# A change to a kernel

A Trainium2 kernel in raw Bass. Each change is traced through the code before it is run; then its result is given, and at the end why.

## The inputs

From the reference program:

~~~python
D_MODEL = 1024
BATCH = 1
SEQ = 512
DEPTH = 2
N_CONV_LAYERS = DEPTH // 2
N_ATTN_LAYERS = DEPTH - N_CONV_LAYERS
CONV_WIDTH = 31
WINDOW_DILATIONS = ((128, 1), (512, 4), (2048, 16))
N_GROUPS = len(WINDOW_DILATIONS)
HEADS_PER_GROUP = 8
HEAD_DIM = 128
GROUP_WIDTH = HEADS_PER_GROUP * HEAD_DIM
Q_WIDTH = N_GROUPS * GROUP_WIDTH
ATTN_OUT_WIDTH = HEADS_PER_GROUP * HEAD_DIM
ATTN_BLOCK = 128
ROPE_THETA = 500000.0
ROT_DIM = HEAD_DIM // 4
NEG_INF = -1e30
N_EXPERTS = 64
TOP_K = 8
EXPERT_DIM = 256
SHARED_DIM = 256
ROUTED_SCALE = 2.5
MOE_ROWS = 128
DEEPNORM_ALPHA = (2.0 * DEPTH) ** 0.25
DEEPNORM_BETA = (8.0 * DEPTH) ** -0.25
LN_EPS = 1e-5
kernel_name = "yoco_conformer_dilated_attn_moe"
_drawn_inputs = setup_inputs
def setup_inputs(seed: int = 0) -> dict:
    key = jax.random.key(seed)
    ks = iter(jax.random.split(key, 32))
    f32 = jnp.float32
    def nrm(shape, scale):
        return jax.random.normal(next(ks), shape, f32) * scale
    D = D_MODEL
    nA, nB = N_CONV_LAYERS, N_ATTN_LAYERS
    return {
        "x": nrm((BATCH, SEQ, D), 1.0),
        "positions": jnp.broadcast_to(jnp.arange(SEQ, dtype=jnp.int32), (BATCH, SEQ)),
        "ln1_g": 1.0 + nrm((DEPTH, D), 0.02),
        "ln1_b": nrm((DEPTH, D), 0.02),
        "ln2_g": 1.0 + nrm((DEPTH, D), 0.02),
        "ln2_b": nrm((DEPTH, D), 0.02),
        "conv_w_in": nrm((nA, D, 2 * D), D ** -0.5),
        "conv_b_in": nrm((nA, 2 * D), 0.02),
        "conv_w_dw": nrm((nA, CONV_WIDTH, D), CONV_WIDTH ** -0.5),
        "conv_b_dw": nrm((nA, D), 0.02),
        "conv_ln_g": 1.0 + nrm((nA, D), 0.02),
        "conv_ln_b": nrm((nA, D), 0.02),
        "conv_w_out": nrm((nA, D, D), D ** -0.5 * DEEPNORM_BETA),
        "conv_b_out": nrm((nA, D), 0.02),
        "w_kv": nrm((D, 2 * Q_WIDTH), D ** -0.5),
        "attn_w_q": nrm((nB, D, Q_WIDTH), D ** -0.5),
        "attn_w_o": nrm((nB, ATTN_OUT_WIDTH, D), ATTN_OUT_WIDTH ** -0.5 * DEEPNORM_BETA),
        "router_w": nrm((DEPTH, D, N_EXPERTS), D ** -0.5),
        "router_bias": nrm((DEPTH, N_EXPERTS), 0.01),
        "exp_w_gate": nrm((DEPTH, N_EXPERTS, D, EXPERT_DIM), D ** -0.5),
        "exp_w_up": nrm((DEPTH, N_EXPERTS, D, EXPERT_DIM), D ** -0.5),
        "exp_w_down": nrm((DEPTH, N_EXPERTS, EXPERT_DIM, D), EXPERT_DIM ** -0.5 * DEEPNORM_BETA),
        "sh_w_gate": nrm((DEPTH, D, SHARED_DIM), D ** -0.5),
        "sh_w_up": nrm((DEPTH, D, SHARED_DIM), D ** -0.5),
        "sh_w_down": nrm((DEPTH, SHARED_DIM, D), SHARED_DIM ** -0.5 * DEEPNORM_BETA),
    }
def setup_inputs(seed=0):
    import zlib
    import numpy as np
    out = dict(_drawn_inputs(seed))
    spreads = {}
    factors = {'conv_ln_b': 2.699, 'conv_b_in': 2.946, 'conv_ln_g': 2.91}
    for name, (base, spread) in spreads.items():
        noise = np.random.default_rng([zlib.crc32(name.encode()), seed]).standard_normal(out[name].shape)
        drawn = base * np.exp(spread * noise) if base else spread * noise
        out[name] = __import__('jax').numpy.asarray(drawn.astype(out[name].dtype))
    for name, factor in factors.items():
        out[name] = (out[name] * factor).astype(out[name].dtype)
    return out
~~~

## The kernel

This version passes the check below. Parts that the changes do not touch are left out, as marked.

~~~python
from contextlib import ExitStack
import numpy as np
import concourse.bass as bass
from concourse import mybir
# ... lines 5 to 10 stand in the diff
P = 128
D = 1024
KT = D // P
T = 512
NT = T // P
TAPS = 31
HEADS = 8
QW = 3 * D
E = 64
F = 256
TOPK = 8
OVER = 32
NB = E + OVER
CH = 2048
# ... lines 25 to 33 left out
def build(nc, x, positions, ln1_g, ln1_b, ln2_g, ln2_b, conv_w_in, conv_b_in, conv_w_dw, conv_b_dw,
          conv_ln_g, conv_ln_b, conv_w_out, conv_b_out, w_kv, attn_w_q, attn_w_o, router_w, router_bias,
          exp_w_gate, exp_w_up, exp_w_down, sh_w_gate, sh_w_up, sh_w_down, inv_freq, out):
    xrows = nc.dram_tensor("xrows", [T, D], F32, kind="Internal").ap()
    acc = nc.dram_tensor("acc", [T + P, D], F32, kind="Internal").ap()
    etab = nc.dram_tensor("etab", [2, NB], I32, kind="Internal").ap()
    stat_ex = nc.dram_tensor("stat_ex", [2, T, 2 * HEADS], F32, kind="Internal").ap()
    ctx = ExitStack()
    with ctx:
        def sb(name, shape, dt=F32):
# ... lines 44 to 53 stand in the diff
        inv_d = sb("inv_d", [P, P])
        iota_f = sb("iota_f", [P, P])
        mask_near = sb("mask_near", [P, 256])
        mask_first = sb("mask_first", [P, 256])
        mask_far = sb("mask_far", [P, 256])
        imod = sb("imod", [P, P], I32)
        RW = sb("RW", [P, 2, KT, E])
        RB = sb("RB", [P, 2, E])
        LNG = sb("LNG", [P, D])
        LNB = sb("LNB", [P, D])
        cosT = sb("cosT", [32, T])
        sinT = sb("sinT", [32, T])
# ... lines 66 to 68 left out
        IDX = sb("IDX", [P, NB], U32)
        GTAB = sb("GTAB", [P, NB])
        IDXG = sb("IDXG", [P, 2], U32)
        IDXS = sb("IDXS", [P, 2], U32)
        base1 = sb("base1", [P, E])
        over_c = sb("over_c", [P, E])
        erow = sb("erow", [1, NB], I32)
# ... lines 76 to 84 left out
        extra = sb("extra", [1, 1], I32)
        etmp = sb("etmp", [32, 2], I32)
# ... lines 87 to 89 left out
        s8i = sb("s8i", [P, NT * 8], I32)
        b8i = sb("b8i", [P, NT * 8], I32)
        p8i = sb("p8i", [P, NT * 8], I32)
# ... lines 93 to 96 left out
        cnt = sb("cnt", [E, 4])
        cntB = sb("cntB", [E, P])
        obs = sb("obs", [P, E + 1])
        tabf = sb("tabf", [P, NB])
        delta = sb("delta", [P, E])
        statN = sb("statN", [P, 2, NT, 2 * HEADS])
        statP = sb("statP", [P, 2, NT, 2 * HEADS])
# ... lines 104 to 109 stand in the diff
            if len(shape) == 2:
                return ap.rearrange("p (a b) -> p a b", a=shape[0])
            if len(shape) == 3:
                return ap.rearrange("p (a b c) -> p a b c", a=shape[0], b=shape[1])
            return ap
        HALO = TAPS - 1
        HP = big(0, KT, HALO + T)
        Y = big(4352, KT, T)
        SG = big(8448, 2, T)
        SQ = big(9472, 2, T)
        RS = big(10496, T)
        DWR = BIG[0:TAPS, 11008:11008 + D]
        ROT = BIG[0:32, 16384:16384 + 4 * T].rearrange("p (a b) -> p a b", a=4)
        POSI = BIG[0:32, 18432:18432 + T]
        BOUT = big(15360, D)
        V = BIG[:, 0:12288].rearrange("p (g n c) -> p g n c", g=3, n=NT)
        O0 = big(12288, NT, D)
        XTP = big(12288, KT, T)
        O12 = big(0, NT, D)
        QT = big(16384, 2, 2, T)
        KTT = big(18432, 2, 2, T)
        PR = big(20480, NT, 256)
        PRT = big(21504, 8, P)
        RT = BIG[0:32, 22528:22528 + 2 * T].rearrange("p (a b) -> p a b", a=2)
        OT = big(4096, HEADS, T)
        SC, BI, BR, MK, GS, GT, SLM = (big(256 * i, NT, E) for i in range(7))
        EQ = BIG[:, 2048:4096].rearrange("p (n j e) -> p n j e", n=NT, j=8)
        EG = BIG[:, 4096:6144].rearrange("p (n j e) -> p n j e", n=NT, j=8)
        PJ = big(6144, 4, P)
        RR = big(6656, 4, 2 * NB)
        SLs = big(7424, 2, F)
        UPs = big(7936, 2, F)
        HSs = big(8448, 2, F)
        HTs = big(8960, 2, F)
# ... lines 144 to 150 stand in the diff
        HTm = big(20736, 2, F)
        s_vec, s_posd, s_zero, s_etab0 = sem("vec_loaded"), sem("pos_loaded"), sem("zeros_stored"), sem("etab_head")
        s_xin = [sem(f"x_loaded{n}") for n in range(NT)]
# ... lines 154 to 164 left out
        s_mu, s_yc, s_sq, s_vm = sem("mean_ready"), sem("centred"), sem("squared"), sem("variance_steps")
        s_std, s_t, s_z = sem("conv_std"), sem("conv_normed"), sem("conv_silu")
        s_mix = [sem(f"mix{i}_product") for i in range(2)]
# ... lines 168 to 179 stand in the diff
        s_et = [sem(f"etab_stored{i}") for i in range(2)]
        s_sgu = [sem(f"shared_gate_up{i}") for i in range(2)]
        s_ssl = [sem(f"shared_silu{i}") for i in range(2)]
# ... lines 183 to 187 left out
        s_ax = [sem(f"acc_tile{i}") for i in range(2)]
        s_acc = [[sem(f"acc_stored{i}_{k}") for k in range(2)] for i in range(2)]
        s_xg0 = [sem(f"gather_cleared{i}") for i in range(2)]
# ... lines 191 to 197 stand in the diff
        s_ht = [sem(f"hidden_transposed{i}") for i in range(2)]
        s_he = [sem(f"hidden_T_copied{i}") for i in range(2)]
# ... lines 200 to 202 left out
        s_scat = [sem(f"scattered{i}") for i in range(2)]
# ... lines 204 to 211 left out
        s_ic = [sem(f"indices_copied{i}") for i in range(2)]
        s_go = [sem(f"indirect_dmas_released{i}") for i in range(2)]
# ... lines 214 to 219 left out
        def wide(src, c):
            return src[:, c * F:(c + 1) * F].rearrange("(k p) n -> p k n", p=P)
# ... lines 222 to 268 left out
        def _(sp):
            def load_chunk(i):
# ... lines 271 to 273 left out
                sp.dma_start(W[:, slot, :].rearrange("p (k n) -> p k n", k=k), src).then_inc(s_w[slot], 16)
            def ln_vectors(r):
# ... lines 276 to 278 left out
                sp.dma_start(LNG[:, :], g[r // 2:r // 2 + 1, :].broadcast_to([P, D])).then_inc(s_gb, 16)
                sp.dma_start(LNB[:, :], b[r // 2:r // 2 + 1, :].broadcast_to([P, D])).then_inc(s_gb, 16)
            def store_xrows(l):
                for n in range(NT):
                    sp.wait_ge(s_norm, 2 * NT * l + n + 1)
                    sp.dma_start(xrows[n * P:(n + 1) * P, :], X[:, n, :]).then_inc(s_xr[l], 16)
            def moe(l):
                freed = freed_first if l == 0 else freed_last
                def load(slot, e):
                    s, c = slot // 3, slot % 3
                    if c < 2:
                        src = (exp_w_gate, exp_w_up)[c][l, bass.ds(e, 1)].rearrange("e (k p) n -> p (e k) n", p=P)
                        dst = W[:, slot, :].rearrange("p (k n) -> p k n", k=KT)
                    else:
                        src = exp_w_down[l, bass.ds(e, 1)].rearrange("e (k p) n -> p (e k) n", p=P)
                        dst = W[:, slot, :].rearrange("p (k n) -> p k n", k=2)
                    sp.dma_start(dst, src).then_inc(s_mw[l][slot], 16)
                for slot in (3, 4, 5, 0, 1, 2):
                    sp.wait_ge(*freed[slot])
                    load(slot, slot // 3)
                for n in range(NT):
                    sp.wait_ge(s_ax[l], n + 1)
                    sp.dma_start(acc[n * P:(n + 1) * P, :], AXB[:, n % 2, :]).then_inc(s_acc[l][n % 2], 16)
                sp.wait_ge(s_tab[l], 2)
                sp.dma_start(etab[l, E:NB].rearrange("(a b) -> a b", b=1), etmp[:, 1:2]).then_inc(s_et[l], 16)
                sp.wait_ge(s_et[l], 16)
# ... lines 305 to 313 stand in the diff
                    load(3 * s + 2, e)
                load_gate_up(2, 0)
                with sp.Fori(0, n - 2) as it:
                    load_gate_up(it * 2 + 3, 1)
                    load_down(it * 2 + 2, 0)
                    load_gate_up(it * 2 + 4, 0)
                    load_down(it * 2 + 3, 1)
# ... lines 321 to 323 left out
                for t in range(NT):
                    if t == 0:
                        sp.wait_ge(s_scat[l], n * 32)
                    sp.dma_start(X[:, t, :], acc[t * P:(t + 1) * P, :]).then_inc(s_back[l], 16)
                return n
            for row, (v, k) in enumerate(((conv_b_in, 16), (conv_b_dw, 8), (conv_ln_g, 8), (conv_ln_b, 8))):
# ... lines 330 to 332 left out
            for n in range(NT):
                sp.dma_start(X[:, n, :], x[0, n * P:(n + 1) * P, :]).then_inc(s_xin[n], 16)
            load_chunk(0)
            load_chunk(1)
            sp.dma_start(POSI.bitcast(I32), positions.broadcast_to([32, T])).then_inc(s_posd, 16)
# ... lines 338 to 340 left out
            sp.dma_start(BOUT, conv_b_out.broadcast_to([P, D])).then_inc(s_gb, 16)
# ... lines 342 to 346 left out
            sp.dma_start(acc[T:T + P, :], XG[:, 0, :]).then_inc(s_zero, 16)
# ... lines 348 to 372 left out
            for n in range(NT):
                sp.wait_ge(s_norm, 3 * NT + n + 1)
                sp.dma_start(out[0, n * P:(n + 1) * P, :], X[:, n, :]).then_inc(s_out, 16)
# ... lines 376 to 378 left out
        def _(pool):
# ... lines 380 to 401 left out
            pool.affine_select(out=ident[:, :], in_=ident[:, :], compare_op=ALU.not_equal, fill=1.0, base=0,
                               pattern=[[-1, P]], channel_multiplier=1)
            pool.affine_select(out=before[:, :], in_=ones[:, :], compare_op=ALU.is_gt, fill=0.0, base=0,
# ... lines 405 to 421 left out
            def moe(l):
                pool.wait_ge(s_norm, 2 * NT * l + NT)
                pool.wait_ge(s_zero, 16)
                link(pool.memset(XG[:, 0:2, :], 0.0))
                for n in range(NT):
# ... lines 427 to 429 left out
                    pool.tensor_tensor(HSs[:, n % 2, :], SLs[:, n % 2, :], UPs[:, n % 2, :], ALU.mult).then_inc(s_sh[l], 1)
                    if n >= 1:
                        mix_in(l, n - 1)
                mix_in(l, NT - 1)
                pool.wait_ge(s_tab[l], 2)
# ... lines 435 to 446 stand in the diff
                    pool.wait_ge(s_yv[l], b + 1)
# ... lines 448 to 470 stand in the diff
                link(pool.tensor_scalar(AXB[:, n % 2, :], X[:, n, :], ALPHA, None, ALU.mult))
                pool.wait_ge(s_sye[l], 2 * n + 2)
                pool.tensor_tensor(AXB[:, n % 2, :], AXB[:, n % 2, :], YS[:, n % 2, :], ALU.add).then_inc(s_ax[l], 1)
# ... lines 474 to 476 left out
            for k in range(KT):
                pool.tensor_copy(XTP[:, k, :].rearrange("p (j i) -> p j i", j=NT),
                                 XT[:, k, :].rearrange("p (i j) -> p j i", j=NT)).then_inc(s_xtp, 1)
            moe(1)
        @block.scalar
        def _(act):
            A = nc.scalar.activation
            def xt_low(q):
                n = q % NT
                act.wait_ge(s_xps, q + 1)
                A(XT[:, 0:4, n * P:(n + 1) * P], PS[:, 4 + 2 * (n % 2), :].rearrange("p (k t) -> p k t", k=4),
                  ACT.Copy).then_inc(s_xta, 1)
            def norm_round(r):
                for n in range(NT):
                    act.wait_ge(s_nvar, NT * r + n + 1)
                    A(std1[:, :], mv[:, 1:2], ACT.Sqrt, bias=eps[:, :]).then_inc(s_nstd, 1)
                    if r < 3:
                        if n >= 1:
                            xt_low(NT * (r + 1) + n - 1)
                if r < 3:
# ... lines 497 to 504 stand in the diff
                        if n >= 2:
                            act.wait_ge(s_sh[l], n - 1)
                        A(SLs[:, n % 2, :], PS[:, 4 + n % 2, 0:F], ACT.Silu).then_inc(s_ssl[l], 1)
                        A(UPs[:, n % 2, :], PS[:, 4 + n % 2, F:2 * F], ACT.Copy).then_inc(s_ssl[l], 1)
                    if n >= 1:
# ... lines 510 to 513 left out
                        A(HTs[:, m % 2, :], PS[:, 6, 0:F], ACT.Copy).then_inc(s_she[l], 1)
                        for h in range(2):
                            act.wait_ge(s_sy[l], 2 * m + h + 1)
                            if m >= 2 and h == 0:
                                act.wait_ge(s_ax[l], m - 1)
# ... lines 519 to 527 stand in the diff
                def out_low(b, s):
                    act.wait_ge(s_yd[l], b + 1)
# ... lines 530 to 552 stand in the diff
            for n in range(NT):
                xt_low(n)
            act.wait_ge(s_vev, 2)
            for j in range(KT):
# ... lines 557 to 559 left out
                A(SG[:, j % 2, :], PS[:, 2 + j % 2, :], ACT.Sigmoid, bias=vecT[:, 8 + j:9 + j]).then_inc(s_sg, 1)
            act.wait_ge(s_ang, 3)
            A(sinT[:, :], ROT[:, 0, :], ACT.Sin).then_inc(s_trig, 1)
            A(cosT[:, :], ROT[:, 1, :], ACT.Sin).then_inc(s_trig, 1)
            for j in range(KT):
# ... lines 565 to 567 left out
                A(SQ[:, j % 2, :], Y[:, j, :], ACT.Square).then_inc(s_sq, 1)
            act.wait_ge(s_vm, KT)
            A(RS, PS[:, 5, :], ACT.Sqrt, bias=eps[:, :]).then_inc(s_std, 1)
            for j in range(KT):
                act.wait_ge(s_t, j + 1)
                A(Y[:, j, :], Y[:, j, :], ACT.Silu, scale=vecT[:, 24 + j:25 + j], bias=vecT[:, 32 + j:33 + j]).then_inc(s_z, 1)
# ... lines 574 to 576 left out
            for c in range(3 * 2 * NT):
                if c % 2 == 0:
                    act.wait_ge(s_v, c + 1)
                    g, hf, n = c // 8, (c // 4) % 2, c % 4
                    A(V[:, g, n, hf * 512:(hf + 1) * 512], PS[:, c % 4, :], ACT.Copy).then_inc(s_ve, 1)
            def qk_copy(i, g, par, item):
                for w, dst in enumerate((QT, KTT)):
                    act.wait_ge(s_qk, 2 * i + w + 1)
                    o = dst[:, par, item, :]
                    if g == 0:
                        A(o, PS[:, w, :], ACT.Copy).then_inc(s_qke, 1)
                    else:
                        A(o.rearrange("p (j i) -> p j i", j=NT), PS[:, w, :].rearrange("p (i j) -> p j i", j=NT),
                          ACT.Copy).then_inc(s_qke, 1)
# ... lines 591 to 599 left out
            def probs_T(u):
                act.wait_ge(s_pt, u + 1)
                A(PRT[:, 0:4, :], PS[:, 4, :].rearrange("p (k t) -> p k t", k=4), ACT.Copy).then_inc(s_pte, 1)
                A(PRT[:, 4:8, :], PS[:, 5, :].rearrange("p (k t) -> p k t", k=4), ACT.Copy).then_inc(s_pte, 1)
# ... lines 604 to 616 left out
            for d in range(2):
                act.wait_ge(s_dve_w, 2 * d + 2)
                for k in range(2):
                    A(wt[:, d, k, :, :], wt[:, d, k, :, :], ACT.Exp).then_inc(s_wexp, 1)
# ... lines 621 to 624 left out
        def _(dve):
# ... lines 626 to 631 left out
            def xt_high(q):
                n = q % NT
                dve.wait_ge(s_xps, q + 1)
                v.tensor_copy(XT[:, 4:8, n * P:(n + 1) * P],
                              PS[:, 5 + 2 * (n % 2), :].rearrange("p (k t) -> p k t", k=4)).then_inc(s_xtv, 1)
            def norm_round(r):
                dve.wait_ge(s_gb, 16 + 32 * (r + 1))
                for n in range(NT):
                    if r % 2 == 0:
# ... lines 641 to 643 left out
                        link(v.scalar_tensor_tensor(X[:, n, :].rearrange("p (a b) -> p a b", a=2),
                                                    X[:, n, :].rearrange("p (a b) -> p a b", a=2), ALPHA,
                                                    PS[:, b:b + 2, :], ALU.mult, ALU.add))
                        if l == 0:
                            link(v.tensor_tensor(X[:, n, :], X[:, n, :], BOUT, ALU.add))
                    elif n == 0:
                        dve.wait_ge(s_back[r // 2], 16 * NT)
                    for h in range(2):
                        last = v.bn_stats(bns[:, h, :], X[:, n, h * 512:(h + 1) * 512])
# ... lines 653 to 656 left out
                    link(v.tensor_scalar(X[:, n, :], X[:, n, :], mv[:, 0:1], rstd1[:, :], ALU.subtract, ALU.mult))
                    link(v.tensor_tensor(X[:, n, :], X[:, n, :], LNG[:, :], ALU.mult))
                    v.tensor_tensor(X[:, n, :], X[:, n, :], LNB[:, :], ALU.add).then_inc(s_norm, 1)
                    if r < 3 and n >= 1:
                        xt_high(NT * (r + 1) + n - 1)
                if r < 3:
                    xt_high(NT * (r + 1) + NT - 1)
# ... lines 664 to 670 stand in the diff
                    last = v.max(m8[:, n, :], BI[:, n, :])
                link(last)
# ... lines 673 to 680 stand in the diff
                link(v.tensor_scalar(grec[:, :], grec[:, :], ROUTED_SCALE, None, ALU.mult))
                link(v.tensor_tensor(GT, GS, grec[:, :].unsqueeze(2).broadcast_to([P, NT, E]), ALU.mult))
                dve.wait_ge(s_pos[l], 2)
                for k in range(3):
                    last = v.tensor_scalar(cnt[:, k:k + 1], PS[0:E, 2, 0:1], float(P * (k + 1)), None, ALU.is_gt)
# ... lines 686 to 693 stand in the diff
                link(v.scalar_tensor_tensor(SLM, pos, float(P), delta[:, :].unsqueeze(1).broadcast_to([P, NT, E]),
                                            ALU.is_ge, ALU.mult))
                link(v.tensor_tensor(SLM, SLM, pos, ALU.add))
                link(v.tensor_tensor(SLM, SLM, base1[:, :].unsqueeze(1).broadcast_to([P, NT, E]), ALU.add))
                link(v.tensor_tensor(SLM, SLM, MK, ALU.mult))
# ... lines 699 to 705 left out
                for n in range(NT):
                    last = v.tensor_tensor(EG[:, n], EQ[:, n], GT[:, n:n + 1, :].broadcast_to([P, 8, E]), ALU.mult)
                link(last)
                link(v.tensor_reduce(g8[:, :, :], EG, AXX, ALU.add))
                s8f = s8[:, :, :].rearrange("p n j -> p (n j)")
                link(v.tensor_scalar(s8i[:, :], s8f, -1.0, None, ALU.add))
# ... lines 712 to 715 left out
                for i in range(NT * 8):
# ... lines 717 to 719 left out
                    v.tensor_scalar(RR[:, i % 4, 0:NB], iota_f[:, 0:NB], b8[:, i:i + 1], pcol[:, 2 + i // 8:3 + i // 8],
                                    ALU.is_equal, ALU.mult)
                    v.tensor_scalar(RR[:, i % 4, NB:2 * NB], iota_f[:, 0:NB], b8[:, i:i + 1],
                                    g8[:, i // 8, i % 8:i % 8 + 1], ALU.is_equal, ALU.mult).then_inc(s_pj[l], 1)
                v.tensor_scalar(tabf[0:32, 0:E], obs[0:32, 1:E + 1], pcol[0:32, 0:1], 0.0,
                                ALU.is_le, ALU.add, accum_out=small[0:32, 0:1])
                link(v.tensor_scalar(small[0:1, 1:2], obs[0:1, E:E + 1], 1.0, None, ALU.add))
                link(v.tensor_scalar(small[0:1, 2:3], small[0:1, 1:2], 0.0, None, ALU.add))
                link(v.tensor_scalar(etmp[:, 1:2], small[0:32, 0:1], float(E - 1), None, ALU.min))
                link(v.tensor_scalar(etmp[0:1, 0:1], small[0:1, 2:3], 0.0, None, ALU.add))
                v.tensor_scalar(extra[0:1, 0:1], etmp[0:1, 0:1], 1, None, ALU.logical_shift_right).then_inc(s_tab[l], 1)
                dve.wait_ge(s_tb[l], NT * 8)
                link(v.tensor_scalar(tabf[:, :], PS[:, 0, 256:256 + NB], 0.0, pcol[:, 1:2],
                                     ALU.is_equal, ALU.mult))
                link(v.tensor_tensor(tabf[:, :], tabf[:, :], PS[:, 0, 256:256 + NB], ALU.add))
                link(v.tensor_copy(GTAB[:, :], PS[:, 0, 256 + NB:256 + 2 * NB]))
                v.tensor_scalar(IDX[:, :], tabf[:, :], -1.0, None, ALU.add).then_inc(s_tab[l], 1)
            def moe(l):
# ... lines 738 to 743 stand in the diff
                        dve.wait_ge(s_ht[l], b - 1)
                    v.scalar_tensor_tensor(Hm[:, s, :], SLm[:, s, :], GTAB[:, bass.ds(b, 1)], PS[:, 3 + s, F:2 * F],
                                           ALU.mult, ALU.mult).then_inc(s_hd[l], 1)
                def hidden_T(b, s):
                    dve.wait_ge(s_ht[l], b + 1)
                    v.tensor_copy(HTm[:, s, :], PS[:, 2, 0:F]).then_inc(s_he[l], 1)
                def out_high(b, s):
                    dve.wait_ge(s_yd[l], b + 1)
                    if not (isinstance(b, int) and b < 2):
                        dve.wait_ge(s_scat[l], (b - 1) * 16)
# ... lines 754 to 764 stand in the diff
                    step(it * 2, 0, True)
                    step(it * 2 + 1, 1, True)
                step(n * 2 - 2, 0, False)
                step(n * 2 - 1, 1, False)
# ... lines 769 to 772 left out
            v.tensor_scalar(mask_far[:, P:256], imod[:, :], 0.0, NEG, ALU.not_equal, ALU.mult).then_inc(s_ang, 1)
            dve.wait_ge(s_posd, 32)
            link(v.tensor_copy(ROT[:, 2, :], POSI.bitcast(I32)))
            link(v.tensor_scalar(ROT[:, 2, :], ROT[:, 2, :], invf[:, :], None, ALU.mult))
            link(v.tensor_scalar(ROT[:, 3, :], ROT[:, 2, :], float(1.0 / (2.0 * np.pi)), None, ALU.mult))
            link(v.tensor_scalar(ROT[:, 3, :], ROT[:, 3, :], MAGIC, None, ALU.add))
            link(v.tensor_scalar(ROT[:, 3, :], ROT[:, 3, :], MAGIC, None, ALU.subtract))
            for c in TWO_PI:
                link(v.scalar_tensor_tensor(ROT[:, 2, :], ROT[:, 3, :], -c, ROT[:, 2, :], ALU.mult, ALU.add))
            v.tensor_scalar(ROT[:, 0, :], ROT[:, 2, :], -PI_LO, PI_LO, ALU.max, ALU.min).then_inc(s_ang, 1)
            link(v.tensor_scalar(ROT[:, 1, :], ROT[:, 2, :], float(np.pi / 2), None, ALU.add))
            link(v.tensor_scalar(ROT[:, 3, :], ROT[:, 1, :], float(np.pi), float(-2.0 * np.pi), ALU.is_gt, ALU.mult))
            link(v.tensor_tensor(ROT[:, 1, :], ROT[:, 1, :], ROT[:, 3, :], ALU.add))
# ... lines 786 to 788 left out
            for j in range(KT):
                dve.wait_ge(s_sg, j + 1)
                v.scalar_tensor_tensor(HP[:, j, HALO:], PS[:, j % 2, :], vecT[:, j:j + 1], SG[:, j % 2, :],
                                       ALU.add, ALU.mult).then_inc(s_h, 1)
                dve.wait_ge(s_h, j + 1)
                link(v.tensor_scalar(Y[:, j, :], HP[:, j, 0:T], dwT[:, j, 0:1], vecT[:, 16 + j:17 + j], ALU.mult, ALU.add))
                for w in range(1, TAPS):
                    ins = v.scalar_tensor_tensor(Y[:, j, :], HP[:, j, w:w + T], dwT[:, j, w:w + 1], Y[:, j, :],
# ... lines 797 to 802 left out
            for j in range(KT):
                v.tensor_tensor(Y[:, j, :], Y[:, j, :], PS[:, 4, :], ALU.subtract).then_inc(s_yc, 1)
            dve.wait_ge(s_std, 1)
            link(v.reciprocal(RS, RS))
            for j in range(KT):
                dve.wait_ge(s_sq, KT)
                v.tensor_tensor(Y[:, j, :], Y[:, j, :], RS, ALU.mult).then_inc(s_t, 1)
# ... lines 810 to 819 left out
            def rotate(i, g, par, item):
                swap = list(range(16, 32)) + list(range(16))
                for w, dst in enumerate((QT, KTT)):
# ... lines 823 to 839 left out
                    v.tensor_tensor(src, RT[:, 0, :], RT[:, 1, :], ALU.add).then_inc(s_rot, 1)
            def row_max(u):
# ... lines 842 to 852 left out
                v.tensor_scalar(st[:, :, h], mx[:, :], -QSCALE, None, ALU.mult).then_inc(s_m, 1)
# ... lines 854 to 870 left out
            for d, st in enumerate((statN, statP)):
                link(v.tensor_tensor(wt[:, d, 2], st[:, 0, :, 0:HEADS], st[:, 1, :, 0:HEADS], ALU.min))
                for k in range(2):
                    v.tensor_tensor(wt[:, d, k], wt[:, d, 2], st[:, k, :, 0:HEADS], ALU.subtract).then_inc(s_dve_w, 1)
# ... lines 875 to 882 left out
            for d, o in enumerate((O0, O12)):
                for n in range(NT):
                    on = o[:, n, :].rearrange("p (h c) -> p h c", h=HEADS)
                    v.tensor_tensor(on, on, wt[:, d, 3, n, :].unsqueeze(2).broadcast_to([P, HEADS, P]),
                                    ALU.mult).then_inc(s_wts, 1)
            for c in range(2 * NT):
                d, n = c // NT, c % NT
                for hf in range(2):
# ... lines 891 to 894 left out
                    else:
# ... lines 896 to 898 left out
                        v.tensor_tensor(dst, dst, src, ALU.add).then_inc(s_ote, 1)
# ... lines 900 to 903 left out
        def _(pe):
            mm = nc.tensor.matmul
            def x_T(q):
# ... lines 907 to 914 left out
                for k in range(KT):
                    last = nc.tensor.transpose(PS[:, 4 + 2 * (n % 2) + k // 4, (k % 4) * P:(k % 4 + 1) * P],
                                               X[:, n, k * P:(k + 1) * P], ident[:, :])
                last.then_inc(s_xps, 1)
            def out_proj(l, lhs, key):
                for c in range(4):
                    landed(pe, (key, c))
                for n in range(NT):
                    if n >= 2:
                        pe.wait_ge(s_norm, 2 * NT * l + n - 1)
                    for h in range(2):
                        for k in range(KT):
                            last = mm(PS[:, 2 * (n % 2) + h, :].rearrange("p (a b) -> p a b", a=2),
                                      lhs[:, k, n * P:(n + 1) * P], pair((key, 2 * h), k), start=(k == 0), stop=(k == KT - 1))
                    last.then_inc(s_mix[l], 1)
            def moe(l):
                pe.wait_ge(s_xta, NT * (2 * l + 2))
                pe.wait_ge(s_xtv, NT * (2 * l + 2))
                pe.wait_ge(s_rw, 64)
                for n in range(NT):
# ... lines 935 to 941 stand in the diff
                        landed(pe, ("su", l))
                    if n >= 2:
                        pe.wait_ge(s_ssl[l], 2 * (n - 1))
                    for k in range(KT):
                        last = mm(PS[:, 4 + n % 2, :].rearrange("p (a b) -> p a b", a=2), XT[:, k, n * P:(n + 1) * P],
                                  pair(("sg", l), k), start=(k == 0), stop=(k == KT - 1))
                    last.then_inc(s_sgu[l], 1)
                def sh_down(n):
# ... lines 950 to 959 left out
                    for h in range(2):
                        if n >= 1:
                            pe.wait_ge(s_sye[l], 2 * (n - 1) + h + 1)
                        for k in range(2):
                            last = mm(PS[:, 7 if h == 0 else 3, :], HTs[:, n % 2, k * P:(k + 1) * P],
                                      wd[:, k, h * 512:(h + 1) * 512], start=(k == 0), stop=(k == 1))
# ... lines 966 to 972 stand in the diff
                    last = mm(PS[:, 1, n * E:(n + 1) * E], before[:, :], MK[:, n, :], start=(n == 0), stop=True)
                last.then_inc(s_pos[l], 1)
                for n in range(NT):
                    last = mm(PS[0:E, 2, 0:2], MK[:, n, :], ones[:, 0:2], start=(n == 0), stop=(n == NT - 1))
# ... lines 977 to 985 stand in the diff
                sh_down(3)
                for i in range(NT * 8):
                    pe.wait_ge(s_pj[l], i + 1)
                    mm(PS[:, 0, 256:256 + 2 * NB], PJ[:, i % 4, :], RR[:, i % 4, :], start=(i == 0),
# ... lines 990 to 992 left out
                n = pe.value_load(extra[0:1, 0:1], min_val=0, max_val=OVER // 2) + E // 2
                def rows_T(b, s, it):
                    pe.wait_ge(s_ga[l][s], it * 16 + 16)
# ... lines 996 to 1015 stand in the diff
                    if not (isinstance(b, int) and b == 0):
                        pe.wait_ge(s_he[l], b)
# ... lines 1018 to 1020 left out
                def down_proj(b, s, it):
                    pe.wait_ge(s_he[l], b + 1)
                    pe.wait_ge(s_mw[l][3 * s + 2], it * 16 + 16)
                    if not (isinstance(b, int) and b == 0):
                        pe.wait_ge(s_ya[l], b)
                        pe.wait_ge(s_yv[l], b)
                    wd = W[:, 3 * s + 2, :].rearrange("p (k n) -> p k n", k=2)
                    for h in range(2):
                        for k in range(2):
                            last = mm(PS[:, 5 + h, :], HTm[:, s, k * P:(k + 1) * P], wd[:, k, h * 512:(h + 1) * 512],
                                      start=(k == 0), stop=(k == 1))
# ... lines 1032 to 1046 stand in the diff
                    step(it * 2, 0, it, True)
                    step(it * 2 + 1, 1, it, True)
                step(n * 2 - 2, 0, n - 1, False)
                step(n * 2 - 1, 1, n - 1, False)
# ... lines 1051 to 1061 left out
            for j in range(KT):
# ... lines 1063 to 1068 left out
                for key, bank in (("a", j % 2), ("g", 2 + j % 2)):
                    for k in range(KT):
                        last = mm(PS[:, bank, :], chunk((key, m))[:, k, c:c + P], XT[:, k, :], start=(k == 0), stop=(k == KT - 1))
                last.then_inc(s_ag, 1)
            for j in range(KT):
                pe.wait_ge(s_y, j + 1)
                last = mm(PS[:, 4, :], inv_d[:, :], Y[:, j, :], start=(j == 0), stop=(j == KT - 1))
            last.then_inc(s_mu, 1)
            for j in range(KT):
                pe.wait_ge(s_sq, j + 1)
                mm(PS[:, 5, :], inv_d[:, :], SQ[:, j % 2, :], start=(j == 0), stop=(j == KT - 1)).then_inc(s_vm, 1)
# ... lines 1080 to 1198 left out
~~~

## The check

Each version is built for the chip and then run in the instruction-level simulator with its race detector on. The run must end, and the outputs must be finite and agree with the reference within bounds. A version can fail by a data race, a semaphore race, a deadlock, NaN or inf, wrong values, a read of memory that it has not written, or a refusal by the build. The simulator fills memory that was never written with NaN and refuses most reads of bytes that still belong to an earlier tile.

## Change 1, to the kernel above

~~~diff
--- before.py
+++ after.py
@@ -5,6 +5,7 @@
 F32 = mybir.dt.float32
 I32 = mybir.dt.int32
 U32 = mybir.dt.uint32
+F32R = mybir.dt.float32r
 ALU = mybir.AluOpType
 ACT = mybir.ActivationFunctionType
 AXX = mybir.AxisListType.X
@@ -44,10 +45,7 @@
             return ctx.enter_context(nc.sbuf_tensor(name, shape, dt))
         def sem(name):
             return ctx.enter_context(nc.semaphore(name))
-        X = sb("X", [P, NT, D])
-        XT = sb("XT", [P, KT, T])
         W = sb("W", [P, SLOTS, CH])
-        BIG = sb("BIG", [P, 23552])
         ident = sb("ident", [P, P])
         before = sb("before", [P, P])
         ones = sb("ones", [P, P])
@@ -104,6 +102,18 @@
         wt = sb("wt", [P, 2, 4, NT, HEADS])
         mx = sb("mx", [P, NT])
         PS = ctx.enter_context(nc.psum_tensor("PS", [P, 8, 512], F32))
+        with ExitStack() as layout:
+            def sb1(name, shape, dt=F32):
+                return layout.enter_context(nc.sbuf_tensor(name, shape, dt))
+            X = sb1("X", [P, NT, D])
+            XT = sb1("XT", [P, KT, T])
+            BIG = sb1("BIG", [P, 23552])
+        WL = [sb(f"WL{i}", [P, 2, CH], F32R) for i in range(2)]
+        WH = sb("WH", [P, 2, 2, CH], F32R)
+        XL = sb("XL", [P, 2, D], F32R)
+        sb("between", [P, 15616 - 10240])
+        XH = sb("XH", [P, 2, D], F32R)
+        sb("behind", [P, 23552 - 17664])
         def big(at, *shape):
             n = int(np.prod(shape))
             ap = BIG[:, at:at + n]
@@ -144,7 +154,6 @@
         YS = big(9472, 2, D)
         AXB = big(11520, 2, D)
         XG = big(13568, 2, D)
-        XGT = big(15616, 2, KT, P)
         YB = big(17664, 2, D)
         SLm = big(19712, 2, F)
         Hm = big(20224, 2, F)
@@ -168,12 +177,12 @@
         s_res = sem("residual_added")
         s_nvar, s_nstd, s_norm = sem("norm_variance"), sem("norm_std"), sem("norm_out")
         s_xr = [sem(f"xrows_stored{i}") for i in range(2)]
-        s_rt = [sem(f"router_logits{i}") for i in range(2)]
-        s_sc = [sem(f"router_scores{i}") for i in range(2)]
-        s_mk = [sem(f"router_mask{i}") for i in range(2)]
+        s_rt = sem("router_logits")
+        s_sc = sem("router_scores")
+        s_mk = sem("router_mask")
         s_pos = [sem(f"ranks_ready{i}") for i in range(2)]
-        s_cb = [sem(f"counts_spread{i}") for i in range(2)]
-        s_ob = [sem(f"overflow_bases{i}") for i in range(2)]
+        s_cb = sem("counts_spread")
+        s_ob = sem("overflow_bases")
         s_pj = [sem(f"onehots{i}") for i in range(2)]
         s_tb = [sem(f"table_steps{i}") for i in range(2)]
         s_tab = [sem(f"tables_ready{i}") for i in range(2)]
@@ -191,7 +200,10 @@
         s_mw = [[sem(f"expert_w{i}_{k}") for k in range(SLOTS)] for i in range(2)]
         s_ga = [[sem(f"gathered{i}_{k}") for k in range(2)] for i in range(2)]
         s_tx = [sem(f"gather_transposed{i}") for i in range(2)]
-        s_te = [sem(f"gather_T_copied{i}") for i in range(2)]
+        s_xh = [sem(f"rows_high{i}") for i in range(2)]
+        s_xl = [sem(f"rows_low{i}") for i in range(2)]
+        s_wh = [sem(f"weights_high{i}") for i in range(2)]
+        s_wl = [sem(f"weights_low{i}") for i in range(2)]
         s_gu = [sem(f"gate_up{i}") for i in range(2)]
         s_sl = [sem(f"expert_silu{i}") for i in range(2)]
         s_hd = [sem(f"expert_hidden{i}") for i in range(2)]
@@ -305,9 +317,9 @@
                 n = sp.value_load(extra[0:1, 0:1], min_val=0, max_val=OVER // 2) + E // 2
                 def load_gate_up(b, s):
                     e = sp.value_load(etab[l:l + 1, bass.ds(b, 1)], min_val=0, max_val=E - 1)
-                    sp.wait_ge(s_gu[l], b - 1)
-                    load(3 * s, e)
-                    load(3 * s + 1, e)
+                    for c in range(2):
+                        sp.wait_ge(s_wl[l], b * 2 - 3 + c)
+                        load(3 * s + c, e)
                 def load_down(b, s):
                     e = sp.value_load(etab[l:l + 1, bass.ds(b, 1)], min_val=0, max_val=E - 1)
                     sp.wait_ge(s_yd[l], b - 1)
@@ -435,12 +447,28 @@
                 pool.wait_ge(s_xr[l], 16 * NT)
                 n = pool.value_load(extra[0:1, 0:1], min_val=0, max_val=OVER // 2) + E // 2
                 def gather(b, s):
+                    used64 = pool.value_load(IDX[64:65, bass.ds(b, 1)].bitcast(I32), min_val=0, max_val=T + P)
+                    used96 = pool.value_load(IDX[96:97, bass.ds(b, 1)].bitcast(I32), min_val=0, max_val=T + P)
                     pool.tensor_copy(IDXG[:, s:s + 1], IDX[:, bass.ds(b, 1)]).then_inc(s_ic[l], 1)
-                    pool.wait_ge(s_ic[l], b + 1 if isinstance(b, int) and b < 2 else b * 2 - 1)
+                    pool.wait_ge(s_ic[l], b + 1 if isinstance(b, int) and b < 3 else b * 2 - 2)
                     pool.sem_inc(s_go[l], 1)
-                    pool.indirect_dma_start(XG[:, s, :], None, xrows, bass.IndirectOffsetOnAxis(IDXG[:, s:s + 1], axis=0),
-                                            bounds_check=T - 1, oob_is_err=False).then_inc(s_ga[l][s], 16)
+                    def rows(r):
+                        pool.indirect_dma_start(XG[0:r, s, :], None, xrows,
+                                                bass.IndirectOffsetOnAxis(IDXG[0:r, s:s + 1], axis=0),
+                                                bounds_check=T - 1, oob_is_err=False).then_inc(s_ga[l][s], 16)
+                    by_size(used64, used96, rows)
+                def by_size(used64, used96, rows):
+                    with pool.If(used64 < T):
+                        with pool.If(used96 < T):
+                            rows(P)
+                        with pool.Else():
+                            rows(96)
+                        pool.sem_inc(s_go[l], 1)
+                    with pool.Else():
+                        rows(64)
                 def scatter(b, s, copies):
+                    used64 = pool.value_load(IDX[64:65, bass.ds(b, 1)].bitcast(I32), min_val=0, max_val=T + P)
+                    used96 = pool.value_load(IDX[96:97, bass.ds(b, 1)].bitcast(I32), min_val=0, max_val=T + P)
                     pool.tensor_copy(IDXS[:, s:s + 1], IDX[:, bass.ds(b, 1)]).then_inc(s_ic[l], 1)
                     pool.wait_ge(s_ic[l], copies)
                     pool.wait_ge(s_ya[l], b + 1)
@@ -448,23 +476,28 @@
                     if not (isinstance(b, int) and b == 0):
                         pool.wait_ge(s_scat[l], b * 16)
                     pool.sem_inc(s_go[l], 1)
-                    pool.indirect_dma_start(acc, bass.IndirectOffsetOnAxis(IDXS[:, s:s + 1], axis=0), YB[:, s, :], None,
-                                            compute_op=ALU.add).then_inc(s_scat[l], 16)
+                    def rows(r):
+                        pool.indirect_dma_start(acc, bass.IndirectOffsetOnAxis(IDXS[0:r, s:s + 1], axis=0), YB[0:r, s, :],
+                                                None, compute_op=ALU.add).then_inc(s_scat[l], 16)
+                    by_size(used64, used96, rows)
                 gather(0, 0)
                 gather(1, 1)
+                pool.wait_ge(s_tx[l], 1)
+                gather(2, 0)
                 for k in range(2):
                     pool.wait_ge(s_acc[l][k], 16 * NT // 2)
                 def step(b, s):
-                    pool.wait_ge(s_tx[l], b + 1)
-                    gather(b + 2, s)
-                    scatter(b, s, b * 2 + 4)
+                    pool.wait_ge(s_tx[l], b + 2)
+                    gather(b + 3, 1 - s)
+                    scatter(b, s, b * 2 + 5)
                 step(0, 0)
                 step(1, 1)
-                with pool.Fori(1, n - 1) as it:
+                with pool.Fori(1, n - 2) as it:
                     step(it * 2, 0)
                     step(it * 2 + 1, 1)
-                scatter(n * 2 - 2, 0, n * 4 - 1)
-                scatter(n * 2 - 1, 1, n * 4)
+                step(n * 2 - 4, 0)
+                for k in range(3):
+                    scatter(n * 2 - 3 + k, (1 + k) % 2, n * 4 - 2 + k)
             def mix_in(l, n):
                 if n >= 2:
                     pool.wait_ge(s_acc[l][n % 2], 16 * (n // 2))
@@ -497,8 +530,8 @@
                     xt_low(NT * (r + 1) + NT - 1)
             def moe(l):
                 act.wait_ge(s_norm, 2 * NT * l + NT)
-                act.wait_ge(s_rt[l], 1)
-                A(SC, PS[:, 0, 0:256].rearrange("p (n e) -> p n e", n=NT), ACT.Sigmoid).then_inc(s_sc[l], 1)
+                act.wait_ge(s_rt, l + 1)
+                A(SC, PS[:, 0, 0:256].rearrange("p (n e) -> p n e", n=NT), ACT.Sigmoid).then_inc(s_sc, 1)
                 for n in range(NT + 1):
                     if n < NT:
                         act.wait_ge(s_sgu[l], n + 1)
@@ -519,9 +552,15 @@
                             A(YS[:, m % 2, h * 512:(h + 1) * 512], PS[:, 7 if h == 0 else 3, :], ACT.Copy).then_inc(s_sye[l], 1)
                 act.wait_ge(s_tab[l], 2)
                 n = act.value_load(extra[0:1, 0:1], min_val=0, max_val=OVER // 2) + E // 2
-                def gather_T(b, s):
+                act.wait_ge(s_ax[l], NT)
+                act.wait_ge(s_xr[l], 16 * NT)
+                def rows_high(b, s):
                     act.wait_ge(s_tx[l], b + 1)
-                    A(XGT[:, s, :, :], PS[:, 0:2, :].rearrange("p a (k t) -> p (a k) t", k=4), ACT.Copy).then_inc(s_te[l], 1)
+                    A(XH[:, s, :], PS[:, 0:2, :].rearrange("p a t -> p (a t)"), ACT.Copy).then_inc(s_xh[l], 1)
+                def weights_high(b, s, it):
+                    for c in range(2):
+                        act.wait_ge(s_mw[l][3 * s + c], it * 16 + 16)
+                        A(WH[:, s, c, :], W[:, 3 * s + c, :], ACT.Copy).then_inc(s_wh[l], 1)
                 def silu(b, s):
                     act.wait_ge(s_gu[l], b + 1)
                     A(SLm[:, s, :], PS[:, 3 + s, 0:F], ACT.Silu).then_inc(s_sl[l], 1)
@@ -530,23 +569,25 @@
                     if not (isinstance(b, int) and b < 2):
                         act.wait_ge(s_scat[l], (b - 1) * 16)
                     A(YB[:, s, 0:512], PS[:, 5, :], ACT.Copy).then_inc(s_ya[l], 1)
-                def step(b, s, more):
+                def step(b, s, it, more):
                     if more:
-                        gather_T(b + 2, s)
+                        weights_high(b + 2, s, it + 1)
+                    if more or s == 0:
+                        silu(b + 1, 1 - s)
+                    if more:
+                        rows_high(b + 2, s)
                     out_low(b, s)
-                    if more:
-                        silu(b + 2, s)
-                gather_T(0, 0)
-                gather_T(1, 1)
+                for s in range(2):
+                    rows_high(s, s)
+                    weights_high(s, s, 0)
                 silu(0, 0)
-                silu(1, 1)
-                step(0, 0, True)
-                step(1, 1, True)
+                step(0, 0, 0, True)
+                step(1, 1, 0, True)
                 with act.Fori(1, n - 1) as it:
-                    step(it * 2, 0, True)
-                    step(it * 2 + 1, 1, True)
-                step(n * 2 - 2, 0, False)
-                step(n * 2 - 1, 1, False)
+                    step(it * 2, 0, it, True)
+                    step(it * 2 + 1, 1, it, True)
+                step(n * 2 - 2, 0, None, False)
+                step(n * 2 - 1, 1, None, False)
             act.wait_ge(s_vps, 1)
             A(vecT[:, :], PS[:, 0, 0:40], ACT.Copy).then_inc(s_vev, 1)
             A(dwT[:, :, :], PS[:, 1, 0:KT * TAPS].rearrange("p (k t) -> p k t", k=KT), ACT.Copy).then_inc(s_vev, 1)
@@ -664,7 +705,7 @@
             def route(l):
                 dve.wait_ge(s_norm, 2 * NT * l + NT)
                 dve.wait_ge(s_rw, 64)
-                dve.wait_ge(s_sc[l], 1)
+                dve.wait_ge(s_sc, l + 1)
                 rb = RB[:, l:l + 1, :].broadcast_to([P, NT, E])
                 link(v.tensor_tensor(BI, SC, rb, ALU.add))
                 for n in range(NT):
@@ -673,8 +714,8 @@
                 for n in range(NT):
                     last = v.match_replace(BR[:, n, :], m8[:, n, :], BI[:, n, :], NEG)
                 link(last)
-                v.tensor_tensor(MK, BI, BR, ALU.not_equal).then_inc(s_mk[l], 1)
-                dve.wait_ge(s_mk[l], 1)
+                v.tensor_tensor(MK, BI, BR, ALU.not_equal).then_inc(s_mk, 1)
+                dve.wait_ge(s_mk, l + 1)
                 link(v.tensor_tensor(GS, SC, MK, ALU.mult))
                 link(v.tensor_reduce(gsum[:, :], GS, AXX, ALU.add))
                 link(v.reciprocal(grec[:, :], gsum[:, :]))
@@ -686,8 +727,8 @@
                 link(last)
                 link(v.tensor_tensor(cnt[:, 3:4], cnt[:, 0:1], cnt[:, 1:2], ALU.add))
                 link(v.tensor_tensor(cnt[:, 3:4], cnt[:, 3:4], cnt[:, 2:3], ALU.add))
-                v.tensor_scalar(cntB[:, :], ones[0:E, :], cnt[:, 3:4], None, ALU.mult).then_inc(s_cb[l], 1)
-                dve.wait_ge(s_ob[l], 1)
+                v.tensor_scalar(cntB[:, :], ones[0:E, :], cnt[:, 3:4], None, ALU.mult).then_inc(s_cb, 1)
+                dve.wait_ge(s_ob, l + 1)
                 link(v.tensor_copy(obs[:, :], PS[:, 2, 128:129 + E]))
                 link(v.scalar_tensor_tensor(delta[:, :], obs[:, 0:E], float(P), over_c[:, :], ALU.mult, ALU.add))
                 pos = PS[:, 1, 0:256].rearrange("p (n e) -> p n e", n=NT)
@@ -738,6 +779,17 @@
                 route(l)
                 dve.wait_ge(s_tab[l], 2)
                 n = dve.value_load(extra[0:1, 0:1], min_val=0, max_val=OVER // 2) + E // 2
+                dve.wait_ge(s_ax[l], NT)
+                dve.wait_ge(s_xr[l], 16 * NT)
+                def rows_low(b, s):
+                    dve.wait_ge(s_xh[l], b + 1)
+                    v.tensor_tensor(XL[:, s, :], PS[:, 0:2, :].rearrange("p a t -> p (a t)"), XH[:, s, :].bitcast(F32),
+                                    ALU.subtract).then_inc(s_xl[l], 1)
+                def weights_low(b, s):
+                    for c in range(2):
+                        dve.wait_ge(s_wh[l], b * 2 + 1 + c)
+                        v.tensor_tensor(WL[s][:, c, :], W[:, 3 * s + c, :], WH[:, s, c, :].bitcast(F32),
+                                        ALU.subtract).then_inc(s_wl[l], 1)
                 def hidden(b, s):
                     dve.wait_ge(s_sl[l], b + 1)
                     if not (isinstance(b, int) and b < 2):
@@ -754,11 +806,17 @@
                     v.tensor_copy(YB[:, s, 512:D], PS[:, 6, :]).then_inc(s_yv[l], 1)
                 def step(b, s, more):
                     hidden_T(b, s)
+                    if more:
+                        weights_low(b + 2, s)
+                    if more or s == 0:
+                        hidden(b + 1, 1 - s)
+                    if more:
+                        rows_low(b + 2, s)
                     out_high(b, s)
-                    if more:
-                        hidden(b + 2, s)
+                for s in range(2):
+                    rows_low(s, s)
+                    weights_low(s, s)
                 hidden(0, 0)
-                hidden(1, 1)
                 step(0, 0, True)
                 step(1, 1, True)
                 with dve.Fori(1, n - 1) as it:
@@ -935,7 +993,7 @@
                     for k in range(KT):
                         last = mm(PS[:, 0, n * E:(n + 1) * E], XT[:, k, n * P:(n + 1) * P], RW[:, l, k, :],
                                   start=(k == 0), stop=(k == KT - 1))
-                last.then_inc(s_rt[l], 1)
+                last.then_inc(s_rt, 1)
                 def sh_gate_up(n):
                     if n == 0:
                         landed(pe, ("sg", l))
@@ -966,7 +1024,7 @@
                         last.then_inc(s_sy[l], 1)
                 sh_gate_up(0)
                 sh_gate_up(1)
-                pe.wait_ge(s_mk[l], 1)
+                pe.wait_ge(s_mk, l + 1)
                 for n in range(NT):
                     for m in range(n):
                         mm(PS[:, 1, n * E:(n + 1) * E], ones[:, :], MK[:, m, :], start=(m == 0), stop=False)
@@ -977,9 +1035,9 @@
                 last.then_inc(s_pos[l], 1)
                 sh_down(0)
                 sh_gate_up(2)
-                pe.wait_ge(s_cb[l], 1)
+                pe.wait_ge(s_cb, l + 1)
                 mm(PS[:, 2, 128:128 + E], cntB[:, :], before[0:E, 0:E], start=True, stop=True)
-                mm(PS[:, 2, 128 + E:130 + E], cntB[:, :], ones[0:E, 0:2], start=True, stop=True).then_inc(s_ob[l], 1)
+                mm(PS[:, 2, 128 + E:130 + E], cntB[:, :], ones[0:E, 0:2], start=True, stop=True).then_inc(s_ob, 1)
                 sh_down(1)
                 sh_gate_up(3)
                 sh_down(2)
@@ -996,20 +1054,22 @@
                     if isinstance(b, int) and b == 0:
                         pass
                     else:
-                        pe.wait_ge(s_te[l], b)
+                        pe.wait_ge(s_xl[l], b)
                     for k in range(KT):
                         last = nc.tensor.transpose(PS[:, k // 4, (k % 4) * P:(k % 4 + 1) * P],
                                                    XG[:, s, k * P:(k + 1) * P], ident[:, :])
                     last.then_inc(s_tx[l], 1)
-                def gate_up(b, s, it):
-                    pe.wait_ge(s_te[l], b + 1)
-                    pe.wait_ge(s_mw[l][3 * s], it * 16 + 16)
-                    pe.wait_ge(s_mw[l][3 * s + 1], it * 16 + 16)
+                def gate_up(b, s):
+                    pe.wait_ge(s_xl[l], b + 1)
+                    pe.wait_ge(s_wl[l], b * 2 + 2)
                     if not (isinstance(b, int) and b < 2):
                         pe.wait_ge(s_hd[l], b - 1)
                     for k in range(KT):
-                        last = mm(PS[:, 3 + s, :].rearrange("p (a b) -> p a b", a=2), XGT[:, s, k, :],
-                                  W[:, 3 * s:3 * s + 2, k * F:(k + 1) * F], start=(k == 0), stop=(k == KT - 1))
+                        xh, xl = XH[:, s, k * P:(k + 1) * P], XL[:, s, k * P:(k + 1) * P]
+                        wh, wl = WH[:, s, :, k * F:(k + 1) * F], WL[s][:, :, k * F:(k + 1) * F]
+                        for i, (a, w) in enumerate(((xh, wh), (xh, wl), (xl, wh))):
+                            last = mm(PS[:, 3 + s, :].rearrange("p (a b) -> p a b", a=2), a, w,
+                                      start=(k == 0 and i == 0), stop=(k == KT - 1 and i == 2))
                     last.then_inc(s_gu[l], 1)
                 def hidden_T(b, s):
                     pe.wait_ge(s_hd[l], b + 1)
@@ -1032,15 +1092,14 @@
                     last.then_inc(s_yd[l], 1)
                 def step(b, s, it, more):
                     hidden_T(b, s)
+                    if more or s == 0:
+                        gate_up(b + 1, 1 - s)
                     if more:
                         rows_T(b + 2, s, it + 1)
                     down_proj(b, s, it)
-                    if more:
-                        gate_up(b + 2, s, it + 1)
                 rows_T(0, 0, 0)
                 rows_T(1, 1, 0)
-                gate_up(0, 0, 0)
-                gate_up(1, 1, 0)
+                gate_up(0, 0)
                 step(0, 0, 0, True)
                 step(1, 1, 0, True)
                 with pe.Fori(1, n - 1) as it:
~~~

### Trace

1. Hunks in order.
- `F32R` added.
- `X`, `XT`, `BIG` move to the end of SBUF in an inner `ExitStack`. `WL`, `WH`, `XL`, `between`, `XH`, `behind` are allocated after it closes.
- `XGT` removed.
- `s_rt`, `s_sc`, `s_mk`, `s_cb`, `s_ob` become single semaphores. `s_te` goes; `s_xh`, `s_xl`, `s_wh`, `s_wl` come.
- SP: `load_gate_up` waits on `s_wl`.
- Pool: gathers run three blocks ahead; indirect DMAs of 64, 96 or 128 rows under `If`.
- ACT: `rows_high`, `weights_high`, new order. DVE: `rows_low`, `weights_low`, new order.
- PE: `gate_up` with three float32r products, banks 3 and 4, one block ahead.

2. Layout, in floats. `X` is 4096, `XT` 4096, `BIG` 23552. `WL0` is 2*2048 = 4096 (over `X`), `WL1` 4096 (over `XT`). Over `BIG`: `WH` 0..8192, `XL` 8192..10240, `between` 5376 to 15616, `XH` 15616..17664, `behind` 5888 to 23552. Both sets total 31744, so space does not grow. `XH` lands on the old `XGT` range; `XG` at 13568 and `YB` at 17664 stay clear.

3. Does `WL` overwrite a live `X` or `XT`? `X` is read by the `xrows` stores and by the `AXB` products. DVE waits `s_ax[l], NT` and `s_xr[l], 16 * NT` before `rows_low`. `XT` is read by the shared gate/up matmuls, and the last `s_ax` follows `s_sye` at 8, hence `sh_down(3)`, which PE issues after `sh_gate_up(3)`. The Trainium skill's TensorE page says matmuls complete in program order. Closed.

4. Does `WH` or `XL` overwrite live routing data? `WH` covers `SC` to `RR`, `SLs` and half of `UPs`; `XL` covers the rest of `UPs`, `HSs`, `HTs` and `YS` up to 10240. ACT waits `s_tab[l], 2`, which follows `s_tb[l], NT * 8`, so `PJ` and `RR` are finished. `s_ax` at 4 closes the shared buffers and `YS`. DVE has the same waits.

5. Return of `X`: SP loads it from `acc` after `s_scat[l], n * 32`. Scatter of block 2n-1 follows `s_ya`, its down projection and `gate_up(2n-1)`, so all `WL`, `WH` and `XH` reads are over. `XT` is rewritten only after the following norm.

6. Merged semaphores: in layer 0 the value is 1, in layer 1 it is 2, and waits are `l + 1`. Each has one increment per layer, and layer 1's comes after layer 0's consumers. Closed. The number of semaphores changes by -5 -2 +8 = +1; the total sits in left-out lines and cannot be formed.

7. SP reload. For b=2, c=0 the wait is 2*2-3 = 1, for c=1 it is 2: exactly the two increments of `weights_low(0, 0)`. For b=4: 5 and 6, block 2. The ACT read of the same slot precedes through `s_wh`. `weights_high(2, 0, 1)` waits `s_mw` at 32, and the second DMA on that slot was issued only after `s_wl`, so two transfers never share a count. Closed.

8. Reuse of `WH[s]`, `XH[s]`: ACT in step b writes block b+2. `silu(b)` ran earlier and waited `s_gu` at b+1, which covers PE's reads, and through PE's `s_xl`/`s_wl` waits DVE's. `WL[s]`: DVE's `hidden_T(b)` waited `s_ht` at b+1, behind `gate_up(b)`. `XL[s]` the same. Closed.

9. PSUM 0 and 1: `rows_T(b)` waits `s_xl` at b, so `rows_low(b-1)` has read both banks, and it followed `s_xh`. ACT and DVE therefore do not read together, which matters because the Trainium skill's PSUM page makes even read against read a collision. Banks 3+s: `gate_up(b)` waits `s_hd` at b-1, that is block b-2 consumed; `hidden` waits `s_sl`, after the silu read. That same `s_hd` wait protects `SLm[s]`. `Hm[1-s]` for b+1 waits `s_ht` at b, as required.

10. Is there a cycle?
- PE: T0, T1 (needs `s_xl` 1), G0 (`s_wl` 2), then step 0: hidden 0, G1, T2, down 0.
- ACT: high rows/weights 0, 1, silu 0, then weights 2, silu 1, rows 2, out 0.
- DVE: low 0, 1, hidden 0, then copy 0, weights 2, hidden 1, rows 2, out 0.
- G1 needs `s_xl` 2 and `s_wl` 4, both from the prologue. Rows 2 need T2, which follows G1 and needs gather 2, issued after `s_tx` 1.
- SP's gate/up 4 sits behind down 2, which waits `s_yd` 1; ACT wants it only in step 2. In the middle (b=10) weights 12 need `down_proj(8)` and `s_wl` 22, both earlier.
- Last: step 2n-2 has `more` False and s=0, so `silu`, `hidden` and `gate_up` of 2n-1 run; step 2n-1 runs none. Counts match on all three engines.

11. Pool counts. Copies: gathers 0, 1, 2 give 1, 2, 3. Step 0: gather 3 waits 4 = 3*2-2, scatter 0 waits 5. Step 1: 6 and 7. The loop covers b=2..2n-5, then step 2n-4 gathers 2n-1. Scatter 2n-3 is copy 4n-2, as written, with slots 1, 0, 1. `gather(b + 3, 1 - s)` refills the slot of b+1 after `s_tx` at b+2. `IDXS[s]` is rewritten after scatter b-1 waited `s_scat` for scatter b-2. Closed.

12. Partial DMAs. Do the branches signal equally? Exactly one `rows` runs in each path, +16 either way. `s_go` gets 2 or 1, and no printed line waits on it. Rows past 64 or 96 in `XG` are memset or older finite data. Ranks fill a block from row 0, and unused entries carry gate 0 and an index at or above T, so skipping their scatter into the spare rows loses nothing. `IDX` is complete at `s_tab` 2, before `value_load`; an unused value up to T+127 stays below `max_val=T + P`.

13. Operands. `XH[:, s, k*P:(k+1)*P]` matches the flattened order of the transposes. Both matmul operands are float32r, written as such by ACT or DVE; output is 512 fp32, one bank. One `start` and one `stop` bracket 24 products. hi*hi + hi*lo + lo*hi drops only lo*lo, so values stay close to fp32. `rows_low` has one PSUM input, and `weights_low`'s two SBUF inputs both start at partition 0, so the hang rule on quadrants does not apply.

14. What remains open is builder capacity: Pool makes about 32 more `value_load` calls per layer, plus one more semaphore. The Trainium skill gives the 256 semaphores on the core, of which some are reserved, but no register limit, so nothing printed yields a refusal. The riskiest new access is DVE's write of `WL[0]` over `X`, closed by `dve.wait_ge(s_xr[l], 16 * NT)` with the `s_ax` wait. The forecast is a pass.

Verdict before the run: it passes the check (chance of passing: 77 in 100).

### Result

The version passed the check.

## Why change 1 passed

A near version failed with a data race:

~~~text
RaceCondition: Single-core race (core 0)
WRITE(XH) without proper synchronization with prior op READ(BIG) that updates acc_stored0_0 to 32, but this WRITE only waited on acc_stored0_0 >= 16. The prior op is SDMA packets on HWDGE queue of SP (qSPDynamicHW) engines 0,1,2,3,4,5,6,7,8,9,10,11,12,13,14,15 (#50 on engine 0).
Prior Instruction I-127 :  SP DMACopy wait:S[acc_tile0]>=3 out=[dt.float32@acc_set+262144:[[1024, 128], [1, 1024]]] in=[dt.float32@BIG_set+11520:[[23552, 128], [1, 1024]]] queue=qSPDynamicHW mode=Copy oob_is_err=True cce_op=AluOpType.bypass single_packet=False ant_dge_precooked=True  update:S[acc_stored0_0]+=16
[cut]
~~~

From that version to this one:

~~~diff
--- before.py
+++ after.py
@@ -112,5 +112,7 @@
         WH = sb("WH", [P, 2, 2, CH], F32R)
         XL = sb("XL", [P, 2, D], F32R)
+        sb("between", [P, 15616 - 10240])
         XH = sb("XH", [P, 2, D], F32R)
+        sb("behind", [P, 23552 - 17664])
         def big(at, *shape):
             n = int(np.prod(shape))
~~~

The narrowest place is where `XH` lands. ACT writes it early: `rows_high(0, 0)` needs `s_tx[l]` at 1, `s_ax[l]` at `NT` and `s_xr[l]`, and none of these says that the `acc` stores have finished reading `AXB`. Pool's `mix_in` waits `s_acc[l][n % 2]` at 16 for n = 2 and 3, so ACT inherits at most 16. Only Pool later waits for 32, before its scatters.

`AXB` is floats 11520 to 13568. With `sb("between", [P, 15616 - 10240])`, `XL` ends at 10240 and `XH` starts at 15616, the old `XGT` range between `XG` and `YB`. It shares no byte with `AXB`, so no wait is owed.

The near version lacks that line, so `XH` starts at 10240, ends at 12288 and covers 768 floats of `AXB` slot 0. The message names that pair: `WRITE(XH)` against the SP store reading `BIG_set+11520` into `acc_set+262144`, which is tile 2 (2·128·1024). That store takes `acc_stored0_0` to 32; the write had waited for 16. The rule, from the message and the code, is that a compute write over bytes an SP store reads must be ordered after that store's completion, here by its full count, waited for or inherited. The Trainium skill's DMA page agrees: only the full increment means complete. `behind` only reserves space up to 23552; its own effect is not run.

On a chip. No chip run of this version is shown, and a pass in the simulator leaves that open.

The trace in hindsight. The forecast was right. Step 2 decided it: it places `XH` at 15616 to 17664 from the `between` size and finds `XG` and `YB` clear. It does not name `AXB`, nor the missing `s_acc` wait on ACT; step 14 put the greatest risk at `WL[0]` over `X` instead. Step 12's unused indices "at or above T" rest on `pcol`, whose filling is left out. Step 14's doubt about registers and the one extra semaphore is settled by the pass, for the builder only.

To carry over. When new tensors are laid over an old arena by allocation order, compute each one's float range, including the spacers. For any overlap that a compute instruction writes, check that its engine waits, or inherits through another engine's wait, for the full count of the DMA still reading there, not merely for the compute that filled the buffer.
